# A change to a kernel

A Trainium2 kernel in Tile for eight cores. Each change is traced through the code before it is run; then its result is given, and at the end why.

## The inputs

From the reference program:

~~~python
D_MODEL = 1024
BATCH = 1
SEQ = 256
DEPTH = 1
DEC_BATCH = 1
DEC_SEQ = 512
PAST_LEN = 128
D_REC = 512
N_REC_HEADS = 8
REC_HEAD = D_REC // N_REC_HEADS
CONV_W = 4
CONV_LEFT = 2
LRU_C = 8.0
D_SGU = 512
N_SGU_HEADS = 8
SGU_HEAD = D_SGU // N_SGU_HEADS
CHUNK = 128
D_MIX = D_REC + D_SGU
D_IN = 2 * D_REC + 2 * D_SGU
N_GROUPS = 4
N_EXP_PER_GROUP = 4
N_EXPERTS = N_GROUPS * N_EXP_PER_GROUP
TOP_K = 2
D_EXPERT = 512
D_PLE = 256
EPS = 1e-6
kernel_name = "hymba_style_rglru_sgu_hiermoe_encoder"
~~~

The reference program's inputs, by name, type and shape, before any split over the cores:

~~~text
x_prompt: bfloat16 [1, 256, 1024]
x_sample: bfloat16 [1, 512, 1024]
p_prompt: bfloat16 [1, 1, 256, 256]
p_sample: bfloat16 [1, 1, 512, 256]
g_mix: bfloat16 [1, 1024]
w_in: bfloat16 [1, 1024, 2048]
conv_w: bfloat16 [1, 4, 512]
conv_b: bfloat16 [1, 512]
lru_w_a: bfloat16 [1, 2, 8, 64, 64]
lru_b_a: bfloat16 [1, 2, 512]
lru_w_x: bfloat16 [1, 2, 8, 64, 64]
lru_b_x: bfloat16 [1, 2, 512]
lru_lambda: bfloat16 [1, 2, 512]
sgu_ln_g: bfloat16 [1, 512]
sgu_ln_b: bfloat16 [1, 512]
sgu_w_s: bfloat16 [1, 8, 128, 128]
sgu_b_s: bfloat16 [1, 8, 128]
g_rec_out: bfloat16 [1, 512]
g_sgu_out: bfloat16 [1, 512]
w_out: bfloat16 [1, 1024, 1024]
g_ffn: bfloat16 [1, 1024]
w_router_group: bfloat16 [1, 1024, 4]
b_router_group: bfloat16 [1, 4]
w_router_expert: bfloat16 [1, 1024, 16]
b_router_expert: bfloat16 [1, 16]
w_exp_gate: bfloat16 [1, 16, 1024, 512]
w_exp_up: bfloat16 [1, 16, 1024, 512]
w_exp_down: bfloat16 [1, 16, 512, 1024]
g_ple: bfloat16 [1, 1024]
w_ple_gate: bfloat16 [1, 1024, 1024]
w_ple_proj: bfloat16 [1, 256, 1024]
g_final: bfloat16 [1024]
~~~

## The kernel

This version passes the check below.

~~~python
import concourse.bass as bass
import concourse.tile as tile
from concourse import mybir
from concourse.masks import make_identity
F32 = mybir.dt.float32
BF = mybir.dt.bfloat16
ALU = mybir.AluOpType
AF = mybir.ActivationFunctionType
AX = mybir.AxisListType
GROUPS = [list(range(8))]
EPS = 1e-6
W = 28
HW = W // 2
NS = 8 * W
def input_shard_spec():
    c8 = ("core_a", "core_b", "hbm")
    return {
        "p_prompt": (None, None, c8, None),
        "p_sample": (None, None, c8, None),
        "conv_w": (None, None, c8),
        "conv_b": (None, c8),
        "lru_w_a": (None, None, c8, None, None),
        "lru_b_a": (None, None, c8),
        "lru_w_x": (None, None, c8, None, None),
        "lru_b_x": (None, None, c8),
        "lru_lambda": (None, None, c8),
        "sgu_ln_g": (None, c8),
        "sgu_ln_b": (None, c8),
        "sgu_w_s": (None, c8, None, None),
        "sgu_b_s": (None, c8, None),
    }
def kernel(tc, ins, outs):
    nc = tc.nc
    from contextlib import ExitStack
    with ExitStack() as st:
        body(nc, tc, ins, outs, st)
def body(nc, tc, ins, outs, st):
    sb = st.enter_context(tc.sbuf_pool(name="sb", bufs=1))
    pp = st.enter_context(tc.psum_pool(name="ps", bufs=8))
    sgs = st.enter_context(tc.sbuf_pool(name="sgs", bufs=3))
    def ps(shape, dt=F32):
        return pp.tile(shape, dt, name="bank")
    shared = {"x_sb": "A", "fin_all": "A", "xT": "B", "z0": "B", "z1": "c1b", "zz1": "c1b", "zz2": "c2", "h": "c2",
              "tr": "c3", "hT": "c3", "ti": "c4", "y0": "c4", "av": "c5", "h2": "c5", "bv": "c6", "th": "c6",
              "dg": "c7", "vh": "c4b", "y1": "c7", "xs0": "c8", "xs1": "c6", "hg": "c9", "xr1": "c4b", "win": "c8", "junkV": "c9", "a2": "c10", "t": "c10"}
    def T(name, shape, dt=F32):
        return sb.tile(shape, dt, name=name, tag=shared.get(name, name))
    def dep(later, earlier):
        tc.add_manual_dep(later.ins, earlier.ins.name,
                          mybir.DependencyInfo(mybir.DependencyClass.Sync, mybir.DependencyReason.DATA))
    man = tc.manual_schedule()
    man.__enter__()
    x_sb = T("x_sb", [128, 6, 1024], BF)
    xs_v = ins["x_sample"][0].rearrange("(i p) d -> p i d", p=128)
    nc.sync.dma_start(x_sb[:, 0:2, :], ins["x_prompt"][0].rearrange("(i p) d -> p i d", p=128))
    nc.sync.dma_start(x_sb[:, 2:4, :], xs_v[:, 0:2, :])
    gmix = T("gmix", [128, 8], BF)
    nc.sync.dma_start(gmix[:], ins["g_mix"][0].rearrange("(k p) -> p k", p=128), allow_slow_non_contiguous=True)
    pid = nc.partition_id()
    win = T("win", [128, 8, 4, 64], BF)
    win_v = ins["w_in"][0].rearrange("(k p) n -> p k n", p=128)
    for slot, q in enumerate((0, 2, 1, 3)):
        nc.scalar.dma_start(win[:, :, slot], win_v[:, :, bass.ds(pid * 64 + q * 512, 64)])
    small = T("small", [128, 3], BF)
    ident = T("ident", [128, 128], BF)
    make_identity(nc, ident[:])
    cw = T("cw", [64, 4], BF)
    cb = T("cb", [128, 2], BF)
    cbv = ins["conv_b"][0].rearrange("(c o) -> c o", o=1)
    wa = T("wa", [128, 64], BF)
    wx = T("wx", [128, 64], BF)
    ws = T("ws", [128, 128], BF)
    lnb = T("lnb", [128, 64], BF)
    bs = T("bs", [1, 128], BF)
    nc.gpsimd.dma_start(small[:, 2:3], ins["lru_lambda"][0].rearrange("d (c o) -> (d c) o", o=1))
    nc.gpsimd.dma_start(ws[:], ins["sgu_w_s"][0, 0])
    nc.gpsimd.dma_start(lnb[:], ins["sgu_ln_b"][0:1, :].to_broadcast([128, 64]))
    nc.gpsimd.dma_start(bs[:], ins["sgu_b_s"][0])
    nc.gpsimd.dma_start(wa[:], ins["lru_w_a"][0, :, 0].rearrange("d i j -> (d i) j"))
    nc.gpsimd.dma_start(wx[:], ins["lru_w_x"][0, :, 0].rearrange("d i j -> (d i) j"))
    nc.gpsimd.dma_start(x_sb[:, 4:6, :], xs_v[:, 2:4, :])
    ones = T("ones", [128, 512], BF)
    nc.vector.memset(ones[:], 1.0)
    onesf = T("onesf", [128, 128])
    nc.vector.memset(onesf[:], 1.0)
    mhalf = T("mhalf", [128, 8])
    nc.vector.memset(mhalf[:], -0.5)
    zz1 = T("zz1", [128, 776], BF)
    nc.vector.memset(zz1[:, 0:2], 0.0)
    nc.vector.memset(zz1[:, 258:260], 0.0)
    nc.vector.memset(zz1[:, 772:773], 0.0)
    bind = T("bind", [128, 2], BF)
    nc.vector.memset(bind[:], 0.0)
    nc.vector.memset(bind[0:64, 0:1], 1.0)
    nc.vector.memset(bind[64:128, 1:2], 1.0)
    spe = T("spe", [128, 4])
    nc.scalar.activation(spe[:, 3:4], mhalf[:, 0:1], AF.Ln, scale=-2.0)
    def warm(n, rhs):
        pw = ps([128, rhs.shape[-1]])
        for i in range(n):
            nc.tensor.matmul(pw[:], ones[0:rhs.shape[0], 0:128], rhs, start=True, stop=True)
    warm(9, ones[:])
    epst = T("epst", [128, 1])
    nc.vector.memset(epst[:], EPS)
    euler = T("euler", [128, 1])
    nc.vector.memset(euler[:], 2.718281828459045)
    wout = T("wout", [128, 8, 1024], BF)
    wo_v = ins["w_out"][0].rearrange("(s r c) n -> s c r n", s=2, c=64)
    gcat = T("gcat", [128, 8], BF)
    xown = T("xown", [96, 1024], BF)
    p_sb = T("p_sb", [96, 256], BF)
    gffn = T("gffn", [96, 1024], BF)
    gple = T("gple", [96, 1024], BF)
    gfin = T("gfin", [96, 1024], BF)
    wr = T("wr", [128, 8, 20], BF)
    br = T("br", [96, 20], BF)
    w1 = T("w1", [128, 2, 8, 512], BF)
    w3 = T("w3", [128, 2, 8, 512], BF)
    w2 = T("w2", [128, 2, 4, 1024], BF)
    wproj = T("wproj", [128, 2, 1024], BF)
    wple = T("wple", [128, 8, 1024], BF)
    def load_expert(dst, src, e, parts=2, after=None):
        v = ins[src][0, bass.ds(pid * 2 + e, 1)].rearrange("o (k p) n -> p (o k) n", p=128)
        n = v.shape[1] // parts
        for i in range(parts):
            d = nc.sync.dma_start(dst[:, e, i * n:i * n + n], v[:, i * n:i * n + n])
            if after is not None:
                dep(d, after)
    xT = T("xT", [128, 8, 768], BF)
    ssq = T("ssq", [128, 6])
    rs = T("rs", [128, 6])
    junkA = T("junkA", [128, 1024], BF)
    junkV = T("junkV", [128, 1024], BF)
    dg = T("dg", [128, 6, 128])
    zz2 = T("zz2", [128, 768])
    g2 = T("g2", [128, 768], BF)
    gsq = T("gsq", [128, 768], BF)
    u = T("u", [128, 768], BF)
    vt = T("vt", [128, 6, 64], BF)
    stt = T("stt", [128, 12])
    spm = T("spm", [128, 1])
    cwf = T("cwf", [64, 4])
    cbf = T("cbf", [128, 2])
    dcw = T("dcw", [64, 4, 2, 64], BF)
    halfi = T("halfi", [128, 2, 64], BF)
    hb = T("hb", [128, 2])
    spr = T("spr", [128, 1])
    wsT = T("wsT", [128, 128], BF)
    B2 = T("B2", [128, 128])
    off = (2, 260, 516)
    seqs = ((0, 256, 2), (256, 512, 260))
    xc = T("xc", [128, 768], BF)
    tr = T("tr", [128, 768])
    ti = T("ti", [128, 768])
    av = T("av", [128, 768])
    a2 = T("a2", [128, 768])
    bv = T("bv", [128, 768])
    hh_ = T("hh_", [128, 768], BF)
    yT = T("yT", [128, 8, 96], BF)
    ysl = (yT[:, :, 0:32], yT[:, :, 32:96])
    p1, p2, pS = {}, {}, {}
    def rev(t0, n):
        return slice(t0 + n - 1, t0 - 1 if t0 else None, -1)
    def own(ap, n):
        return ap.rearrange("c (s f) -> c s f", s=8)
    def transpose_x(j):
        for i in (2 * j, 2 * j + 1):
            pt = ps([128, 8, 128], BF)
            for k in range(8):
                nc.tensor.transpose(pt[:, k, :], x_sb[:, i, k * 128:(k + 1) * 128], ident[:])
            ev = nc.vector.tensor_copy(xT[:, :, i * 128:(i + 1) * 128], pt[:])
        return ev
    def sumsq(i, dve=False):
        if dve:
            nc.vector.tensor_tensor_reduce(junkV[:], x_sb[:, i, :], x_sb[:, i, :], 1.0, 0.0, ALU.mult, ALU.add, ssq[:, i:i + 1])
        else:
            nc.scalar.activation(junkA[:], x_sb[:, i, :], AF.Square, accum_out=ssq[:, i:i + 1])
    def scale_rows(j):
        js = slice(2 * j, 2 * j + 2)
        nc.vector.tensor_scalar(ssq[:, js], ssq[:, js], 1.0 / 1024, EPS, ALU.mult, ALU.add)
        nc.gpsimd.tensor_tensor(rs[:, js], ssq[:, js], mhalf[:, 0:2], ALU.pow)
    def scale_mm(j):
        S = ps([128, 256])
        for ii in range(2):
            i = 2 * j + ii
            nc.vector.tensor_scalar(dg[:, i, :], ident[:], rs[:, i:i + 1], None, ALU.mult)
            nc.tensor.matmul(S[:, ii * 128:(ii + 1) * 128], onesf[:], dg[:, i, :], start=True, stop=True)
        Ss = T("Ss%d" % (j % 2), [128, 256])
        nc.scalar.copy(Ss[:], S[:])
        pS[j] = Ss
    def z_mm(j, m):
        p = ps([128, 256])
        for k in range(8):
            nc.tensor.matmul(p[:], win[:, k, 2 * m:2 * m + 2, :].rearrange("p q c -> p (q c)"),
                             xT[:, k, j * 256:(j + 1) * 256], start=k == 0, stop=k == 7)
        (p1, p2)[m][j] = p
    def z_out(j, m):
        if m:
            cs = slice(j * 256, (j + 1) * 256)
            nc.vector.tensor_tensor(zz2[:, cs], p2[j][:], pS[j][:], ALU.mult)
            nc.scalar.activation(g2[:, cs], zz2[:, cs], AF.Gelu_apprx_tanh)
            nc.gpsimd.tensor_tensor(gsq[64:128, cs], g2[64:128, cs], g2[64:128, cs], ALU.mult)
        else:
            nc.vector.tensor_tensor(zz1[:, off[j]:off[j] + 256], p1[j][:], pS[j][:], ALU.mult)
    def gelu_u(j):
        nc.scalar.activation(u[64:128, j * 256:(j + 1) * 256], zz1[64:128, off[j]:off[j] + 256], AF.Gelu_apprx_tanh)
    def stats_mm(j):
        pst = pstat[0]
        js = slice(2 * j, 2 * j + 2)
        pv = ps([128, 2, 64], BF)
        for ii in range(2):
            ts = slice((2 * j + ii) * 128, (2 * j + ii + 1) * 128)
            nc.tensor.transpose(pv[:, ii, :], g2[64:128, ts], ident[64:128, 64:128])
            nc.tensor.matmul(pst[:, 2 * j + ii:2 * j + ii + 1], g2[64:128, ts], ones[64:128, 0:1], start=True, stop=True)
        for ii in range(2):
            i = 2 * j + ii
            nc.tensor.matmul(pst[:, 6 + i:7 + i], gsq[64:128, i * 128:(i + 1) * 128], ones[64:128, 0:1], start=True, stop=True)
        return pv
    def conv(q, c0, c1):
        t0, n, o = seqs[q]
        m = c1 - c0
        pc = ps([128, m])
        for k in range(4):
            nc.tensor.matmul(pc[:], dcw[:, k].rearrange("p a c -> p (a c)"), zz1[0:64, o - 2 + c0 + k:o - 2 + c0 + k + m],
                             start=k == 0, stop=k == 3)
        nc.scalar.activation(xc[0:64, t0 + c0:t0 + c1], pc[0:64, :], AF.Identity, bias=cbf[0:64, 0:1])
        last = t0 + n - 1 - c1
        nc.vector.tensor_scalar(xc[64:128, t0 + n - 1 - c0:last if last >= 0 else None:-1], pc[64:128, :], cbf[64:128, 0:1], None, ALU.add)
    def gates(q):
        t0, n, o = seqs[q]
        s = slice(t0, t0 + n)
        for (dst, w, b) in ((tr, wa, 0), (ti, wx, 1)):
            pr = ps([128, n])
            nc.tensor.matmul(pr[0:64, :], w[0:64, :], xc[0:64, s], start=True, stop=True)
            nc.tensor.matmul(pr[64:128, :], w[64:128, :], xc[64:128, s], start=True, stop=True)
            nc.scalar.activation(dst[:, s], pr[:], AF.Tanh, bias=hb[:, b:b + 1], scale=0.5)
        nc.vector.scalar_tensor_tensor(bv[:, s], ti[:, s], 1.0, xc[:, s], ALU.add, ALU.mult)
    def decay(q):
        t0, n, o = seqs[q]
        s = slice(t0, t0 + n)
        nc.scalar.activation(av[:, s], tr[:, s], AF.Exp, bias=spm[:], scale=spm[:])
        nc.vector.scalar_tensor_tensor(a2[:, s], av[:, s], 1.0, av[:, s], ALU.min, ALU.mult)
        nc.vector.tensor_scalar(a2[:, s], a2[:, s], 1.0, None, ALU.min)
    def root(q):
        t0, n, o = seqs[q]
        s = slice(t0, t0 + n)
        nc.scalar.activation(a2[:, s], a2[:, s], AF.Sqrt, bias=1.0, scale=-1.0)
    def scan(q):
        t0, n, o = seqs[q]
        s = slice(t0, t0 + n)
        nc.vector.tensor_tensor(bv[:, s], bv[:, s], a2[:, s], ALU.mult)
        nc.vector.tensor_tensor_scan(hh_[:, s], av[:, s], bv[:, s], 0.0, ALU.mult, ALU.add)
        ph = ps([64, n])
        nc.tensor.matmul(ph[:], halfi[:, 0, :], hh_[:, s], start=True, stop=False)
        nc.tensor.matmul(ph[:], halfi[:, 1, :], hh_[:, rev(t0, n)], start=False, stop=True)
        return ph
    def rec_out(q, ph):
        t0, n, o = seqs[q]
        nc.vector.tensor_tensor(ysl[q][0:64], own(ph[:], n), own(g2[0:64, t0:t0 + n], n), ALU.mult)
    def win_scale(slot, eng):
        eng.tensor_tensor(win[:, :, slot], win[:, :, slot], gmix[:].unsqueeze(2).to_broadcast([128, 8, 64]), ALU.mult)
    def sgu_mm(q):
        t0, n, o = seqs[q]
        pm = ps([128, n])
        for i in range(n // 128):
            nc.tensor.matmul(pm[64:128, i * 128:(i + 1) * 128], vh[:, t0 // 128 + i, :], wsT[:], start=True, stop=True)
        return pm
    def sgu_out(q, pm):
        t0, n, o = seqs[q]
        s = slice(t0, t0 + n)
        nc.vector.scalar_tensor_tensor(sgt[64:128, s].rearrange("c (i t) -> c i t", t=128),
                                       pm[64:128, :].rearrange("c (i t) -> c i t", t=128), cbf[64:128, 1:2],
                                       B2[64:128, :].unsqueeze(1).to_broadcast([64, n // 128, 128]), ALU.mult, ALU.add)
        nc.gpsimd.tensor_tensor(ysl[q][64:128], own(sgt[64:128, s], n), own(u[64:128, s], n), ALU.mult)
    sgt = T("sgt", [128, 768], BF)
    vh = T("vh", [128, 6, 64], BF)
    def recurrence_constants():
        nc.vector.tensor_copy(cwf[:], cw[:])
        nc.vector.tensor_copy(cbf[:, 0:1], cb[:, 0:1])
        nc.vector.tensor_copy(cbf[64:128, 1:2], cb[64:128, 1:2])
        for k in range(4):
            nc.vector.tensor_scalar(dcw[:, k], ident[0:64, 0:64].unsqueeze(1).to_broadcast([64, 2, 64]), cwf[:, k:k + 1], None, ALU.mult)
    def recurrence_constants2():
        nc.vector.tensor_scalar(halfi[:].rearrange("p a c -> p (a c)"), ident[:], 0.5, None, ALU.mult)
        nc.vector.tensor_scalar(hb[:], small[:, 0:2], 0.5, None, ALU.mult)
        nc.vector.tensor_scalar(spr[:], small[:, 2:3], -1.0, 0.0, ALU.mult, ALU.max)
        nc.vector.tensor_tensor(spr[:], spr[:], spe[:, 2:3], ALU.add)
        nc.vector.tensor_scalar(spm[:], spr[:], -4.0, None, ALU.mult)
    ev = transpose_x(0)
    sumsq(0)
    sumsq(1)
    for j, k in ((0, "lru_b_a"), (1, "lru_b_x")):
        dep(nc.sync.dma_start(small[:, j:j + 1], ins[k][0].rearrange("d (c o) -> (d c) o", o=1)), ev)
    nc.sync.dma_start(cw[:], ins["conv_w"][0].rearrange("k c -> c k"), allow_slow_non_contiguous=True)
    nc.sync.dma_start(cb[0:64, 0:1], cbv)
    nc.sync.dma_start(cb[64:128, 0:1], cbv)
    nc.sync.dma_start(cb[64:128, 1:2], ins["sgu_ln_g"][0].rearrange("(c o) -> c o", o=1))
    for s_ in range(2):
        for hf in range(2):
            nc.sync.dma_start(wout[s_ * 64:s_ * 64 + 64, hf * 4:hf * 4 + 4], wo_v[s_][:, hf * 4:hf * 4 + 4])
    nc.sync.dma_start(gcat[0:64, :], ins["g_rec_out"][0].rearrange("(r c) -> c r", c=64), allow_slow_non_contiguous=True)
    nc.sync.dma_start(gcat[64:128, :], ins["g_sgu_out"][0].rearrange("(r c) -> c r", c=64), allow_slow_non_contiguous=True)
    load_expert(w1, "w_exp_gate", 0)
    scale_rows(0)
    transpose_x(1)
    warm(9, ones[:])
    win_scale(0, nc.vector)
    win_scale(1, nc.vector)
    sumsq(2)
    sumsq(3)
    z_mm(0, 0)
    scale_rows(1)
    nc.vector.scalar_tensor_tensor(spe[:, 0:1], small[:, 2:3], -1.0, small[:, 2:3], ALU.mult, ALU.min)
    nc.gpsimd.tensor_tensor(spe[:, 1:2], euler[:], spe[:, 0:1], ALU.pow)
    win_scale(2, nc.vector)
    win_scale(3, nc.vector)
    z_mm(1, 0)
    nc.scalar.activation(spe[:, 2:3], spe[:, 1:2], AF.Ln, bias=1.0)
    scale_mm(0)
    z_mm(0, 1)
    recurrence_constants()
    scale_mm(1)
    z_out(0, 0)
    sumsq(4)
    sumsq(5)
    transpose_x(2)
    z_out(1, 0)
    scale_rows(2)
    z_out(0, 1)
    z_mm(1, 1)
    z_mm(2, 1)
    z_out(1, 1)
    scale_mm(2)
    conv(0, 0, 256)
    z_mm(2, 0)
    recurrence_constants2()
    gelu_u(0)
    z_out(2, 1)
    conv(1, 0, 255)
    pstat = [ps([128, 12])]
    pv0 = stats_mm(0)
    pv1 = stats_mm(1)
    z_out(2, 0)
    gates(0)
    pv2 = stats_mm(2)
    nc.vector.tensor_copy(stt[:], pstat[0][:])
    st_all = T("st_all", [128, 8, 12])
    with tc.collective(replica_groups=GROUPS, shared_outs=[st_all[:]], sems=1) as cc:
        cc.remote_dma_broadcast_einops(st_all[:], stt[:], remote_sem=cc.sems[0], repeat="R p f -> S p R f")
        cc.wait_inc(cc.sems[0], 16, acquire=[st_all[:]])
    conv(1, 255, 512)
    gelu_u(1)
    gelu_u(2)
    gcf = T("gcf", [128, 8])
    nc.vector.tensor_copy(gcf[:], gcat[:])
    pws = ps([128, 128], BF)
    nc.tensor.transpose(pws[:], ws[:], ident[:])
    for j, pv in enumerate((pv0, pv1, pv2)):
        nc.vector.tensor_copy(vt[:, 2 * j:2 * j + 2, :], pv[:])
    nc.vector.tensor_copy(wsT[:], pws[:])
    warm(2, ones[:])
    sts = T("sts", [128, 12])
    got_stats = nc.vector.tensor_reduce(sts[:], st_all[:].rearrange("p r s -> p s r"), AX.X, ALU.add)
    nc.vector.tensor_scalar(sts[:], sts[:], 1.0 / 512, None, ALU.mult)
    var = T("var", [128, 6])
    nc.vector.tensor_tensor(var[:], sts[:, 0:6], sts[:, 0:6], ALU.mult)
    nc.vector.tensor_tensor(var[:], sts[:, 6:12], var[:], ALU.subtract)
    nc.vector.tensor_scalar(var[:], var[:], 0.0, EPS, ALU.max, ALU.add)
    rstd = T("rstd", [128, 6])
    nc.gpsimd.tensor_tensor(rstd[:], var[:], mhalf[:, 0:6], ALU.pow)
    gates(1)
    pB = ps([128, 128])
    nc.tensor.matmul(pB[64:128, :], lnb[:], wsT[:], start=True, stop=False)
    nc.tensor.matmul(pB[64:128, :], ones[0:1, 0:64], bs[:], start=False, stop=True)
    nc.vector.tensor_copy(B2[64:128, :], pB[64:128, :])
    for i in range(6):
        nc.vector.tensor_scalar(vh[:, i, :], vt[:, i, :], sts[:, i:i + 1], rstd[:, i:i + 1], ALU.subtract, ALU.mult)
    decay(1)
    decay(0)
    root(1)
    root(0)
    for r in range(5):
        nc.scalar.mul(wout[:, r], wout[:, r], gcf[:, r:r + 1])
    pm0 = sgu_mm(0)
    pm1 = sgu_mm(1)
    ph1 = scan(1)
    sgu_out(0, pm0)
    sgu_out(1, pm1)
    warm(4, ones[:])
    ph0 = scan(0)
    rec_out(1, ph1)
    rec_out(0, ph0)
    utri = T("utri", [96, 96], BF)
    nc.gpsimd.memset(utri[:], 0.0)
    nc.gpsimd.affine_select(out=utri[:], in_=utri[:], compare_op=ALU.is_ge, fill=1.0, base=0,
                            pattern=[[-1, 96]], channel_multiplier=1)
    iota1 = T("iota1", [96, W], BF)
    nc.gpsimd.iota(iota1[:], [[1, W]], base=1, channel_multiplier=0, allow_small_or_imprecise_dtypes=True)
    late = [(xown[0:32, :], ins["x_prompt"][0, bass.ds(pid * 32, 32), :]),
            (xown[32:96, :], ins["x_sample"][0, bass.ds(pid * 64, 64), :]),
            (gffn[:], ins["g_ffn"][0:1, :].to_broadcast([96, 1024])),
            (wr[:, :, 0:4], ins["w_router_group"][0].rearrange("(k p) e -> p k e", p=128)),
            (wr[:, :, 4:20], ins["w_router_expert"][0].rearrange("(k p) e -> p k e", p=128)),
            (br[:, 0:4], ins["b_router_group"][0:1, :].to_broadcast([96, 4])),
            (br[:, 4:20], ins["b_router_expert"][0:1, :].to_broadcast([96, 16])),
            (p_sb[0:32, :], ins["p_prompt"][0, 0]), (p_sb[32:96, :], ins["p_sample"][0, 0])]
    for (d_, s_) in late:
        dep(nc.sync.dma_start(d_, s_, allow_slow_non_contiguous=True), got_stats)
    dep(nc.sync.dma_start(wproj[:], ins["w_ple_proj"][0].rearrange("(k p) n -> p k n", p=128)), got_stats)
    load_expert(w3, "w_exp_up", 0, after=got_stats)
    mg = T("mg", [128, 8, 96], BF)
    with tc.collective(replica_groups=GROUPS, shared_outs=[mg[:]], sems=1) as cc:
        cc.remote_dma_broadcast_einops(mg[:], yT[:], remote_sem=cc.sems[0], rearrange="R P S F -> S P R F")
        cc.wait_inc(cc.sems[0], 16, acquire=[mg[:]])
    warm(7, yT[:].rearrange("p s f -> p (s f)")[:, 0:512])
    for r in range(5, 8):
        nc.vector.tensor_scalar(wout[:, r], wout[:, r], gcf[:, r:r + 1], None, ALU.mult)
    msq = T("msq", [128, 8, 96], BF)
    got_mg = nc.vector.tensor_tensor(msq[:], mg[:], mg[:], ALU.mult)
    load_expert(w2, "w_exp_down", 0, after=got_mg)
    load_expert(w1, "w_exp_gate", 1, after=got_mg)
    h = T("h", [96, 1024])
    hg = T("hg", [96, 1024], BF)
    hgT = T("hgT", [128, 8, 96], BF)
    sq1 = T("sq1", [96, 4])
    s2 = T("s2", [96, 2])
    pab = {}
    def wout_mm(n, lo, hi):
        ns = slice(n * 256, (n + 1) * 256)
        if lo == 0:
            pab[n] = (ps([96, 256]), ps([96, 256]))
        pa, pb = pab[n]
        for r in range(lo, hi):
            nc.tensor.matmul(pa[:], mg[0:64, r, :], wout[0:64, r, ns], start=r == 0, stop=r == 7)
            nc.tensor.matmul(pb[:], mg[64:128, r, :], wout[64:128, r, ns], start=r == 0, stop=r == 7)
    def h_out(n):
        ns = slice(n * 256, (n + 1) * 256)
        pa, pb = pab[n]
        nc.vector.scalar_tensor_tensor(h[:, ns], pa[:], s2[:, 0:1], xown[:, ns], ALU.mult, ALU.add)
        nc.vector.scalar_tensor_tensor(h[:, ns], pb[:], s2[:, 1:2], h[:, ns], ALU.mult, ALU.add)
        if n == 3:
            nc.vector.tensor_tensor(hg[:, 768:896], h[:, 768:896], gffn[:, 768:896], ALU.mult)
            nc.gpsimd.tensor_tensor(hg[:, 896:1024], h[:, 896:1024], gffn[:, 896:1024], ALU.mult)
        else:
            nc.gpsimd.tensor_tensor(hg[:, ns], h[:, ns], gffn[:, ns], ALU.mult)
        nc.scalar.activation(junkA[0:96, ns], h[:, ns], AF.Square, accum_out=sq1[:, n:n + 1])
    def hg_tr(n):
        pt = ps([128, 2, 96], BF)
        for k in range(2):
            nc.tensor.transpose(pt[:, k, :], hg[:, n * 256 + k * 128:n * 256 + (k + 1) * 128], ident[0:96, 0:96])
        nc.scalar.copy(hgT[:, 2 * n:2 * n + 2, :], pt[:])
    wout_mm(0, 0, 5)
    pss = ps([96, 2])
    for r in range(8):
        nc.tensor.matmul(pss[:], msq[:, r, :], bind[:], start=r == 0, stop=r == 7)
    sm = T("sm", [96, 2])
    nc.scalar.activation(sm[:], pss[:], AF.Sqrt, bias=epst[0:96, :], scale=1.0 / 512)
    nc.vector.reciprocal(s2[:], sm[:])
    wout_mm(0, 5, 8)
    h_out(0)
    wout_mm(1, 0, 8)
    h_out(1)
    wout_mm(2, 0, 8)
    hg_tr(0)
    h_out(2)
    wout_mm(3, 0, 8)
    hg_tr(1)
    h_out(3)
    pT = T("pT", [128, 2, 96], BF)
    ppt = ps([128, 2, 96], BF)
    for k in range(2):
        nc.tensor.transpose(ppt[:, k, :], p_sb[:, k * 128:(k + 1) * 128], ident[0:96, 0:96])
    hg_tr(2)
    nc.scalar.copy(pT[:], ppt[:])
    hg_tr(3)
    def rms(sq, nm):
        m = T("m" + nm, [96, 1])
        nc.vector.tensor_reduce(m[:], sq[:], AX.X, ALU.add)
        nc.vector.tensor_scalar(m[:], m[:], 1.0 / 1024, EPS, ALU.mult, ALU.add)
        r = T("r" + nm, [96, 1])
        nc.gpsimd.tensor_tensor(r[:], m[:], mhalf[0:96, 0:1], ALU.pow)
        return r
    r1 = rms(sq1, "f")
    pl = ps([96, 20])
    for k in range(8):
        nc.tensor.matmul(pl[:], hgT[:, k, :], wr[:, k, :], start=k == 0, stop=k == 7)
    lg = T("lg", [96, 20])
    nc.vector.scalar_tensor_tensor(lg[:], pl[:], r1[:], br[:], ALU.mult, ALU.add)
    t = T("t", [96, 1024], BF)
    nc.scalar.mul(t[:], hg[:], r1[:])
    gm = T("gm", [96, 2])
    nc.vector.tensor_reduce(gm[:, 0:1], lg[:, 0:4], AX.X, ALU.max)
    pen = T("pen", [96, 4])
    nc.vector.tensor_scalar(pen[:], lg[:, 0:4], gm[:, 0:1], -1e30, ALU.is_lt, ALU.mult)
    le = T("le", [96, 16])
    nc.vector.tensor_tensor(le[:].rearrange("p (g e) -> p g e", g=4), lg[:, 4:20].rearrange("p (g e) -> p g e", g=4),
                            pen[:].unsqueeze(2).to_broadcast([96, 4, 4]), ALU.add)
    m8 = T("m8", [96, 8])
    nc.vector.max(m8[:], le[:])
    mask = T("mask", [96, 16], BF)
    nc.vector.tensor_scalar(mask[:], le[:], m8[:, 1:2], None, ALU.is_ge)
    proj = T("proj", [96, 1024])
    pj = [ps([96, 512]) for n in range(2)]
    for n in range(2):
        for k in range(2):
            nc.tensor.matmul(pj[n][:], pT[:, k, :], wproj[:, k, n * 512:(n + 1) * 512], start=k == 0, stop=k == 1)
    ppos = ps([96, 16])
    nc.tensor.matmul(ppos[:], utri[:], mask[:], start=True, stop=True)
    posm = T("posm", [96, 8, 2], BF)
    nc.vector.scalar_tensor_tensor(posm[:].rearrange("p d e -> p (d e)"), ppos[:], 1.0, mask[:], ALU.add, ALU.mult)
    warm(3, ones[:])
    P = T("P", [96, 2, 8, W], BF)
    for e in range(2):
        nc.vector.tensor_tensor(P[:, e], iota1[:].unsqueeze(1).to_broadcast([96, 8, W]),
                                posm[:, :, e:e + 1].to_broadcast([96, 8, W]), ALU.is_equal)
    for n in range(2):
        nc.scalar.mul(proj[:, n * 512:(n + 1) * 512], pj[n][:], 0.5)
    xr = [T("xr%d" % e, [128, 2, 8, 4, W], BF) for e in range(2)]
    with tc.collective(replica_groups=GROUPS, shared_outs=[xr[0][:], xr[1][:]], sems=3) as cc:
        for e in range(2):
            xs = T("xs%d" % e, [128, 2, 8, 4, W], BF)
            for kk in range(4):
                pg = ps([128, 2, 8, W])
                for k in range(2):
                    nc.tensor.matmul(pg[:, k].rearrange("p d w -> p (d w)"), t[:, (2 * kk + k) * 128:(2 * kk + k + 1) * 128],
                                     P[:, e].rearrange("p d w -> p (d w)"), start=True, stop=True)
                ev = nc.vector.tensor_copy if kk % 2 else nc.scalar.copy
                k2 = 2 * (kk % 2)
                ev(xs[:, kk // 2, :, k2:k2 + 2, :].rearrange("p d k w -> p k d w"), pg[:])
                if kk % 2:
                    cc.remote_dma_broadcast_einops(xr[e][:, kk // 2].rearrange("p r k w -> p r (k w)"),
                                                   xs[:, kk // 2].rearrange("p r k w -> p r (k w)"),
                                                   remote_sem=cc.sems[kk // 2 if e == 0 else 2], rearrange="R P S F -> S P R F")
        cc.wait_inc(cc.sems[0], 16, acquire=[xr[0][:, 0]])
        cc.wait_inc(cc.sems[1], 16, acquire=[xr[0][:, 1]])
        cc.wait_inc(cc.sems[2], 32, acquire=[xr[1][:]])
    nc.vector.tensor_scalar(gm[:, 1:2], gm[:, 0:1], -1.0, None, ALU.mult)
    nm1 = T("nm1", [96, 1])
    nc.vector.tensor_scalar(nm1[:], m8[:, 0:1], -1.0, None, ALU.mult)
    ge = T("ge", [96, 4])
    gs = T("gs", [96, 1])
    nc.scalar.activation(ge[:], lg[:, 0:4], AF.Exp, bias=gm[:, 1:2], accum_out=gs[:])
    ex = T("ex", [96, 16])
    nc.scalar.activation(ex[:], le[:], AF.Exp, bias=nm1[:])
    sx = T("sx", [96, 16])
    es = T("es", [96, 1])
    nc.vector.scalar_tensor_tensor(sx[:], le[:], m8[:, 1:2], ex[:], ALU.is_ge, ALU.mult, accum_out=es[:])
    den = T("den", [96, 1])
    nc.vector.tensor_tensor(den[:], es[:], gs[:], ALU.mult)
    nc.vector.reciprocal(den[:], den[:])
    gate = T("gate", [96, 8, 2], BF)
    nc.vector.tensor_scalar(gate[:].rearrange("p r e -> p (r e)"), sx[:], den[:], None, ALU.mult)
    ovg = T("ovg", [96, 16])
    nc.vector.scalar_tensor_tensor(ovg[:], posm[:].rearrange("p d e -> p (d e)"), float(W),
                                   gate[:].rearrange("p d e -> p (d e)"), ALU.is_gt, ALU.mult)
    pcnt = ps([1, 16])
    nc.tensor.matmul(pcnt[:], ones[0:96, 0:1], mask[:], start=True, stop=True)
    cntf = T("cntf", [1, 1])
    nc.vector.tensor_reduce(cntf[:], pcnt[:], AX.X, ALU.max)
    cnti = T("cnti", [1, 1], mybir.dt.int32)
    nc.vector.tensor_copy(cnti[:], cntf[:])
    Pg = T("Pg", [96, 2, 2, 8, HW], BF)
    PTg = T("PTg", [8 * HW, 4, 96], BF)
    for e in range(2):
        for a in range(2):
            nc.vector.tensor_tensor(Pg[:, e, a], P[:, e, :, a * HW:(a + 1) * HW], gate[:, :, e:e + 1].to_broadcast([96, 8, HW]), ALU.mult)
    hT = T("hT", [128, 2, 4, NS], BF)
    z = [T("z%d" % e, [8 * HW, 2, 2, 512], BF) for e in range(2)]
    y = [T("y%d" % e, [8 * HW, 2, 2, 512], BF) for e in range(2)]
    first = [None]
    def gate_up(e):
        xv = [xr[e][:, k // 4, :, k % 4].rearrange("p r (a b) -> p a r b", a=2) for k in range(8)]
        for m in range(4):
            pgu = ps([128, 2, NS])
            ms_ = slice(m * 128, (m + 1) * 128)
            for j, w in enumerate((w1, w3)):
                for k in range(8):
                    mm = nc.tensor.matmul(pgu[:, j, :].rearrange("p (a r b) -> p a r b", a=2, r=8), w[:, e, k, ms_], xv[k],
                                          start=k == 0, stop=k == 7)
                    first[0] = first[0] or mm
            sg = sgs.tile([128, NS], BF, name="sg")
            nc.scalar.activation(sg[:], pgu[:, 0, :], AF.Silu)
            nc.vector.tensor_tensor(hT[:, e, m, :], sg[:], pgu[:, 1, :], ALU.mult)
    def down(e, n):
        for a in range(2):
            py = ps([8 * HW, 512])
            for m in range(4):
                nc.tensor.matmul(py[:], hT[:, e, m, a * 8 * HW:(a + 1) * 8 * HW], w2[:, e, m, n * 512:(n + 1) * 512],
                                 start=m == 0, stop=m == 3)
            ev = nc.vector.tensor_copy if a else nc.scalar.copy
            ev(y[e][:, n, a], py[:])
    def send(cc, e, n, sem):
        cc.remote_dma_broadcast_einops(z[e][:, n].rearrange("p a f -> p (a f)"), y[e][:, n].rearrange("p a f -> p (a f)"),
                                       remote_sem=sem, rearrange="R (S w) f -> S (R w) f")
    warm(4, t[:, 0:512])
    gate_up(0)
    load_expert(w3, "w_exp_up", 1, after=first[0])
    load_expert(w2, "w_exp_down", 1, after=first[0])
    for hf in range(4):
        nc.sync.dma_start(wple[:, 2 * hf:2 * hf + 2], ins["w_ple_gate"][0].rearrange("(k p) n -> p k n", p=128)[:, 2 * hf:2 * hf + 2])
    nc.sync.dma_start(gple[:], ins["g_ple"][0:1, :].to_broadcast([96, 1024]))
    nc.sync.dma_start(gfin[:], ins["g_final"].rearrange("(o n) -> o n", o=1).to_broadcast([96, 1024]))
    ptg = ps([8 * HW, 4, 96], BF)
    for e in range(2):
        for a in range(2):
            nc.tensor.transpose(ptg[:, 2 * e + a, :], Pg[:, e, a].rearrange("p d b -> p (d b)"), ident[0:96, 0:96])
    nc.vector.tensor_copy(PTg[:], ptg[:])
    with tc.collective(replica_groups=GROUPS, shared_outs=[z[0][:]], sems=1) as cc:
        for n in range(2):
            down(0, n)
            send(cc, 0, n, cc.sems[0])
        cc.wait_inc(cc.sems[0], 32, acquire=[z[0][:]])
    gate_up(1)
    with tc.collective(replica_groups=GROUPS, shared_outs=[z[1][:]], sems=2) as cc:
        for n in range(2):
            down(1, n)
            send(cc, 1, n, cc.sems[n])
        for n in range(2):
            cc.wait_inc(cc.sems[n], 16, acquire=[z[1][:, n]])
    count = nc.values_load(cnti[0:1, 0:1], min_val=0, max_val=96)
    with tc.If(count > W):
        tT = T("tT", [128, 8, 96], BF)
        ptt = ps([128, 8, 96], BF)
        for k in range(8):
            nc.tensor.transpose(ptt[:, k, :], t[:, k * 128:(k + 1) * 128], ident[0:96, 0:96])
        nc.vector.tensor_copy(tT[:], ptt[:])
        hTf = T("hTf", [128, 4, 96], BF)
        sgf = T("sgf", [128, 96], BF)
        ovt = T("ovt", [96, 16])
        with tc.For_i(0, 16, 1) as ex_:
            for (dst, src) in ((w1, "w_exp_gate"), (w3, "w_exp_up"), (w2, "w_exp_down")):
                nc.sync.dma_start(dst[:, 0], ins[src][0, bass.ds(ex_, 1)].rearrange("o (k p) n -> p (o k) n", p=128))
            for m in range(4):
                pf = [ps([128, 96]) for j in range(2)]
                for j, w in enumerate((w1, w3)):
                    for k in range(8):
                        nc.tensor.matmul(pf[j][:], w[:, 0, k, m * 128:(m + 1) * 128], tT[:, k, :], start=k == 0, stop=k == 7)
                nc.scalar.activation(sgf[:], pf[0][:], AF.Silu)
                nc.vector.tensor_tensor(hTf[:, m, :], sgf[:], pf[1][:], ALU.mult)
            for n in range(2):
                pd = ps([96, 512])
                for m in range(4):
                    nc.tensor.matmul(pd[:], hTf[:, m, :], w2[:, 0, m, n * 512:(n + 1) * 512], start=m == 0, stop=m == 3)
                nc.vector.scalar_tensor_tensor(h[:, n * 512:(n + 1) * 512], pd[:], ovg[:, 0:1], h[:, n * 512:(n + 1) * 512], ALU.mult, ALU.add)
            nc.vector.tensor_copy(ovt[:], ovg[:])
            nc.vector.tensor_copy(ovg[:, 0:15], ovt[:, 1:16])
    h2 = T("h2", [96, 1024])
    t2 = T("t2", [96, 1024], BF)
    t2T = T("t2T", [128, 8, 96], BF)
    sq2 = T("sq2", [96, 4])
    pc0 = [ps([96, 512]) for n in range(2)]
    def combine(e, n):
        for a in range(2):
            nc.tensor.matmul(pc0[n][:], PTg[:, 2 * e + a, :], z[e][:, n, a], start=(e == 0 and a == 0), stop=(e == 1 and a == 1))
    combine(0, 0)
    combine(0, 1)
    pq = [ps([96, 512]) for n in range(2)]
    def h2_out(q):
        qs = slice(q * 256, (q + 1) * 256)
        nc.vector.tensor_tensor(h2[:, qs], h[:, qs], pc0[q // 2][:, (q % 2) * 256:(q % 2 + 1) * 256], ALU.add)
        nc.vector.tensor_tensor(t2[:, qs], h2[:, qs], gple[:, qs], ALU.mult)
        nc.scalar.activation(junkA[0:96, qs], h2[:, qs], AF.Square, accum_out=sq2[:, q:q + 1])
    def t2_tr(q):
        pt = ps([128, 2, 96], BF)
        for k in range(2):
            nc.tensor.transpose(pt[:, k, :], t2[:, q * 256 + k * 128:q * 256 + (k + 1) * 128], ident[0:96, 0:96])
        nc.scalar.copy(t2T[:, 2 * q:2 * q + 2, :], pt[:])
    def ple_mm(n, k0, k1):
        for k in range(k0, k1):
            nc.tensor.matmul(pq[n][:], t2T[:, k, :], wple[:, k, n * 512:(n + 1) * 512], start=k == 0, stop=k == 7)
    combine(1, 0)
    h2_out(0)
    h2_out(1)
    warm(3, ones[:, 0:256])
    t2_tr(0)
    t2_tr(1)
    combine(1, 1)
    h2_out(2)
    h2_out(3)
    ple_mm(0, 0, 4)
    t2_tr(2)
    ple_mm(1, 0, 4)
    t2_tr(3)
    ple_mm(0, 4, 8)
    ple_mm(1, 4, 8)
    r2 = rms(sq2, "p")
    r2h = T("r2h", [96, 1])
    nc.vector.tensor_scalar(r2h[:], r2[:], 0.5, None, ALU.mult)
    th = T("th", [96, 1024])
    sq3 = T("sq3", [96, 4])
    fin = T("fin", [96, 4, 256], BF)
    fin_all = T("fin_all", [96, 8, 1024], BF)
    r_all = T("r_all", [96, 8])
    with tc.collective(replica_groups=GROUPS, shared_outs=[fin_all[:], r_all[:]], sems=2) as cc:
        qsl = [slice(q * 256, (q + 1) * 256) for q in range(4)]
        for q in range(4):
            qs = qsl[q]
            nc.scalar.activation(th[:, qs], pq[q // 2][:, (q % 2) * 256:(q % 2 + 1) * 256], AF.Tanh, scale=r2h[:])
            nc.vector.scalar_tensor_tensor(th[:, qs], th[:, qs], 1.0, proj[:, qs], ALU.add, ALU.mult)
            nc.vector.tensor_tensor(h2[:, qs], h2[:, qs], th[:, qs], ALU.add)
            (nc.vector if q == 3 else nc.gpsimd).tensor_tensor(fin[:, q], h2[:, qs], gfin[:, qs], ALU.mult)
            cc.remote_dma_broadcast_einops(fin_all[:, :, qs], fin[:, q], remote_sem=cc.sems[0], repeat="R p f -> S p R f")
            if q:
                nc.scalar.activation(junkA[0:96, qsl[q - 1]], h2[:, qsl[q - 1]], AF.Square, accum_out=sq3[:, q - 1:q])
        nc.scalar.activation(junkA[0:96, qsl[3]], h2[:, qsl[3]], AF.Square, accum_out=sq3[:, 3:4])
        r3 = rms(sq3, "o")
        cc.remote_dma_broadcast_einops(r_all[:], r3[:], remote_sem=cc.sems[1], repeat="R p f -> S p (R f)")
        cc.wait_inc(cc.sems[0], 64, acquire=[fin_all[:]])
        cc.wait_inc(cc.sems[1], 16, acquire=[r_all[:]])
    o0 = outs[0][0].rearrange("(r p) d -> p r d", p=32)
    o1 = outs[1][0].rearrange("(r p) d -> p r d", p=64)
    for (r0, n) in ((0, 1), (1, 1), (2, 2), (4, 2), (6, 2)):
        for r in range(r0, r0 + n):
            nc.vector.tensor_scalar(fin_all[:, r], fin_all[:, r], r_all[:, r:r + 1], None, ALU.mult)
        nc.sync.dma_start(o1[:, r0:r0 + n], fin_all[32:96, r0:r0 + n])
        nc.scalar.dma_start(o0[:, r0:r0 + n], fin_all[0:32, r0:r0 + n])
    man.__exit__(None, None, None)
~~~

## The check

Each version is built for the chip and then run in the instruction-level simulator with its race detector on. The run must end, and the outputs must be finite and agree with the reference within bounds. A version can fail by a data race, a semaphore race, a deadlock, NaN or inf, wrong values, a read of memory that it has not written, or a refusal by the build. The simulator fills memory that was never written with NaN and refuses most reads of bytes that still belong to an earlier tile. Tile gives a tile its slot at its first write; tiles of one tag take their slots in the order in which the code first writes them, while other ready work may be reordered; a deadlock over slots is found when the kernel is built.

## Change 1, to the kernel above

~~~diff
--- before.py
+++ after.py
@@ -9,7 +9,7 @@
 AX = mybir.AxisListType
 GROUPS = [list(range(8))]
 EPS = 1e-6
-W = 28
+W = 14
 HW = W // 2
 NS = 8 * W
 def input_shard_spec():
@@ -508,11 +508,17 @@
     nc.tensor.matmul(ppos[:], utri[:], mask[:], start=True, stop=True)
     posm = T("posm", [96, 8, 2], BF)
     nc.vector.scalar_tensor_tensor(posm[:].rearrange("p d e -> p (d e)"), ppos[:], 1.0, mask[:], ALU.add, ALU.mult)
+    pcnt = ps([1, 16])
+    nc.tensor.matmul(pcnt[:], ones[0:96, 0:1], mask[:], start=True, stop=True)
     warm(3, ones[:])
     P = T("P", [96, 2, 8, W], BF)
     for e in range(2):
         nc.vector.tensor_tensor(P[:, e], iota1[:].unsqueeze(1).to_broadcast([96, 8, W]),
                                 posm[:, :, e:e + 1].to_broadcast([96, 8, W]), ALU.is_equal)
+    cntf = T("cntf", [1, 1])
+    nc.vector.tensor_reduce(cntf[:], pcnt[:], AX.X, ALU.max)
+    cnti = T("cnti", [1, 1], mybir.dt.int32)
+    nc.vector.tensor_copy(cnti[:], cntf[:])
     for n in range(2):
         nc.scalar.mul(proj[:, n * 512:(n + 1) * 512], pj[n][:], 0.5)
     xr = [T("xr%d" % e, [128, 2, 8, 4, W], BF) for e in range(2)]
@@ -534,6 +540,7 @@
         cc.wait_inc(cc.sems[0], 16, acquire=[xr[0][:, 0]])
         cc.wait_inc(cc.sems[1], 16, acquire=[xr[0][:, 1]])
         cc.wait_inc(cc.sems[2], 32, acquire=[xr[1][:]])
+    count = nc.values_load(cnti[0:1, 0:1], min_val=0, max_val=96)
     nc.vector.tensor_scalar(gm[:, 1:2], gm[:, 0:1], -1.0, None, ALU.mult)
     nm1 = T("nm1", [96, 1])
     nc.vector.tensor_scalar(nm1[:], m8[:, 0:1], -1.0, None, ALU.mult)
@@ -553,12 +560,6 @@
     ovg = T("ovg", [96, 16])
     nc.vector.scalar_tensor_tensor(ovg[:], posm[:].rearrange("p d e -> p (d e)"), float(W),
                                    gate[:].rearrange("p d e -> p (d e)"), ALU.is_gt, ALU.mult)
-    pcnt = ps([1, 16])
-    nc.tensor.matmul(pcnt[:], ones[0:96, 0:1], mask[:], start=True, stop=True)
-    cntf = T("cntf", [1, 1])
-    nc.vector.tensor_reduce(cntf[:], pcnt[:], AX.X, ALU.max)
-    cnti = T("cnti", [1, 1], mybir.dt.int32)
-    nc.vector.tensor_copy(cnti[:], cntf[:])
     Pg = T("Pg", [96, 2, 2, 8, HW], BF)
     PTg = T("PTg", [8 * HW, 4, 96], BF)
     for e in range(2):
@@ -617,7 +618,12 @@
             send(cc, 1, n, cc.sems[n])
         for n in range(2):
             cc.wait_inc(cc.sems[n], 16, acquire=[z[1][:, n]])
-    count = nc.values_load(cnti[0:1, 0:1], min_val=0, max_val=96)
+    pc0 = [ps([96, 512]) for n in range(2)]
+    def combine(e, n):
+        for a in range(2):
+            nc.tensor.matmul(pc0[n][:], PTg[:, 2 * e + a, :], z[e][:, n, a], start=(e == 0 and a == 0), stop=(e == 1 and a == 1))
+    combine(0, 0)
+    combine(0, 1)
     with tc.If(count > W):
         tT = T("tT", [128, 8, 96], BF)
         ptt = ps([128, 8, 96], BF)
@@ -648,12 +654,6 @@
     t2 = T("t2", [96, 1024], BF)
     t2T = T("t2T", [128, 8, 96], BF)
     sq2 = T("sq2", [96, 4])
-    pc0 = [ps([96, 512]) for n in range(2)]
-    def combine(e, n):
-        for a in range(2):
-            nc.tensor.matmul(pc0[n][:], PTg[:, 2 * e + a, :], z[e][:, n, a], start=(e == 0 and a == 0), stop=(e == 1 and a == 1))
-    combine(0, 0)
-    combine(0, 1)
     pq = [ps([96, 512]) for n in range(2)]
     def h2_out(q):
         qs = slice(q * 256, (q + 1) * 256)
~~~

### Trace

1. Hunks in order:
 - `W = 28` becomes 14, so HW=7 and NS=112. It resizes iota1, P, xs, xr, Pg, PTg, hT, z, y, pg, pgu, py and the threshold `float(W)`.
 - pcnt moves ahead of `warm(3, ones[:])`; cntf and cnti move ahead of the pj scaling.
 - `values_load` moves to just after the xr collective.
 - pc0 and `combine(0, *)` move ahead of `tc.If(count > W)`; their old copies go.

2. Shapes at W=14. pg `[128, 2, 8, W]` is 224 fp32, 896 bytes, one bank. pgu `[128, 2, NS]` is also 896 bytes, and its j=0 group ends before j=1 starts, so a bank-wide bit clear destroys no partial sum. py is `[56, 512]`, exactly 2 KiB. `hT[:, e, m, a*56:(a+1)*56]` gives M=56. PTg is `[56, 4, 96]` and `z[e][:, n, a]` is `[56, 512]`, so combine contracts K=56 on both sides.

3. Does an odd HW break an operand? xv for a=1 starts 7 bf16 in, 14 bytes: a multiple of the element size, which the Trainium skill's SBUF page accepts. The ptg transposes write 96 two-byte columns per block, 192 bytes, even and word-aligned, so no pairing spills. The 56 is their partition count. Closed.

4. Exchange: `R (S w) f -> S (R w) f` on 56 rows gives w=7: destination S takes rows 7S..7S+6, and sender R lands at 7R; last rows 49..55. All 56 rows of z are written by eight senders. The waits stay 32 for z0 and 16 per n for z1. Could 7 rows change the increment? By the DMA page, fewer participating engines have their missing increments supplied by the issuing sequencer for local HWDGE. How the remote helper forms its 16 is not printed. No printed line ties it to w.

5. Moved counter. mask is written by `is_ge` before the pcnt matmul; ones has 96 rows available. PSUM slots then: pj0, pj1, ppos, pcnt, warm: five of eight. pcnt is drained by `tensor_reduce(cntf[:], pcnt[:]...)`, and pj by the following muls, before the pg tiles need more. cnti is written on Vector before `values_load`. Its own tag has no later writer, so the early load sees the final count.

6. Is the conditional now reached? Two picks for 96 tokens over 16 experts average 12, so a maximum above 14 is very likely on some core. The body must therefore be right. Take ranks 1, 14, 15: utri fills 1 where j>p, so ppos counts earlier tokens and posm is 1-based. Rank 14 matches iota1's last entry; rank 15 matches none and passes `is_gt 14`. Each token-expert pair is served exactly once.

7. Body by hand. Trip 0 loads expert 0 into slot 0 of w1, w3, w2, whose earlier users precede it; it adds `pd*ovg[:, 0:1]` to h, then shifts. Trip 7 sees original column 7; trip 15 sees column 15. Column order d*2+e equals the expert number. t stays live in c10, since a2 finished much earlier. h is read by h2_out only afterwards. The body holds no collective, so differing branch choices across cores leave no peer-side step inside it.

8. PSUM across the block. pc0[0] and pc0[1] are first written before the If and read after it, so two banks stay held. The body writes ptt, then eight pf and two pd per trip. Would the ninth tile demand pc0's bank? Slots come from a free pool and six remain. pf pairs are released by Silu and the product, pd by the add into h. At most a few are live, so progress does not need pc0 released.

9. Does the body damage the open accumulation? Its start flags clear bits in their own banks only, and pc0's two banks are not handed out. `combine(1, n)` then accumulates with start false onto set bits. combine(0, *) reads PTg, copied from ptg earlier, and z0, acquired by `wait_inc(cc.sems[0], 32...)`. Nothing rewrites z0 before combine.

10. Weighing: rank arithmetic, tile sizes and moved reads all close. The riskiest new access is pc0 held open over the likely-taken loop; the free-slot allocation with six remaining banks closes it. Residual risks are a slot deadlock at build if allocation were stricter, and the remote helper's handling of seven rows. The forecast is a pass.

Verdict before the run: it passes the check (chance of passing: 66 in 100).

### Result

The version deadlocked.

~~~text
concourse.bass_interp.DeadlockException: Deadlock detected!
Tile bank_1120 (needed by I-1118, BassTileConditionalBlock from kernel.py::627) is waiting for a slot of tag 'bank' (without tag= or offset=, a tile's tag is its name) of pool 'ps' (bufs=8); only 2 of that tag's slots are held (by bank_1112, bank_1113), but this control-flow block can't start until as many are free as its body uses.
If the tiles on a line above must be live at the same time, raise bufs= for their tag or give some of them another tag.
Core 0, ins I-1248, InstMatmult from kernel.py::624 deadlocked waiting for instruction I-1118, BassTileConditionalBlock from kernel.py::627 to start in instruction I-1248
Core 0, ins I-1249, InstMatmult from kernel.py::624 deadlocked waiting for instruction I-1248, InstMatmult from kernel.py::624 to start in instruction I-1249
Core 0, ins I-1250, InstTensorTensor from kernel.py::660 deadlocked waiting for instruction I-1249, InstMatmult from kernel.py::624 to complete in instruction I-1250
Core 0, ins I-1250, InstTensorTensor from kernel.py::660 deadlocked waiting for instruction I-1233, InstTensorScalarPtr from kernel.py::650 to complete in instruction I-1250
Core 0, ins I-1250, InstTensorTensor from kernel.py::660 deadlocked waiting for instruction I-1118, BassTileConditionalBlock from kernel.py::627 to start in instruction I-1250
Core 0, ins I-1251, InstTensorTensor from kernel.py::661 deadlocked waiting for instruction I-1250, InstTensorTensor from kernel.py::660 to complete in instruction I-1251
Core 0, ins I-1252, InstActivation from kernel.py::662 deadlocked waiting for instruction I-1250, InstTensorTensor from kernel.py::660 to complete in instruction I-1252
Core 0, ins I-1252, InstActivation from kernel.py::662 deadlocked waiting for instruction I-1118, BassTileConditionalBlock from kernel.py::627 to start in instruction I-1252
[cut]
~~~

## Trying a fix

The message says that `bank_1120`, likely `ptt`, waits for a slot of `ps`: `bank_1112` and `bank_1113` hold two, and block I-1118 cannot start until as many slots are free as its body uses. The two are `pc0`, first written by the moved `combine(0, 0)` and `combine(0, 1)`. They must outlive the `If`, since `h2_out` reads them after it. Six of eight slots remain. The body makes eleven tiles: `ptt`, four `pf` pairs and two `pd`, so it likely claims all eight slots. I-1248 on line 624 waits for the block, yet `pc0` is released only after I-1248's sum is read. One repair is to bring the body to six slots with `combine(0, *)` kept early. One `pf` pair and one `pd` per trip leave four body tiles. More slots would not do, because PSUM has eight banks.

~~~diff
--- before.py
+++ after.py
@@ -637,6 +637,6 @@
             for (dst, src) in ((w1, "w_exp_gate"), (w3, "w_exp_up"), (w2, "w_exp_down")):
                 nc.sync.dma_start(dst[:, 0], ins[src][0, bass.ds(ex_, 1)].rearrange("o (k p) n -> p (o k) n", p=128))
+            pf = [ps([128, 96]) for j in range(2)]
             for m in range(4):
-                pf = [ps([128, 96]) for j in range(2)]
                 for j, w in enumerate((w1, w3)):
                     for k in range(8):
@@ -644,6 +644,6 @@
                 nc.scalar.activation(sgf[:], pf[0][:], AF.Silu)
                 nc.vector.tensor_tensor(hTf[:, m, :], sgf[:], pf[1][:], ALU.mult)
+            pd = ps([96, 512])
             for n in range(2):
-                pd = ps([96, 512])
                 for m in range(4):
                     nc.tensor.matmul(pd[:], hTf[:, m, :], w2[:, 0, m, n * 512:(n + 1) * 512], start=m == 0, stop=m == 3)
~~~

The body now names `ptt`, two `pf` and one `pd`: four slots against six free, so the block can start beside `pc0` under either a peak or a total count. Each reused bank is rewritten only after Silu, the product or the add into `h` has read it, an order that Tile supplies. The new risk is small. The build stopped first, so the overflow loop, now probably taken, and the seven-row exchange remain untested. Chance of passing: 79 in 100.

The patched version passed the check.

The run confirms that the body, cut to `ptt`, one `pf` pair and one `pd`, starts beside the held `pc0`; the patched version was not run on a chip. It cures the fault for the check and keeps the whole change. Given up is overlap inside the body: each `pf` or `pd` bank must be read before its next group. Neither hunk ran alone; by count, the `pf` hunk might suffice, with five tiles.

## Why change 1 failed

The deciding rule comes from the message: a control-flow block "can't start until as many are free as its body uses". Slots held across the block are not available to it. The exact demand is not printed, but six free slots were too few for the old body, and eight were enough in the kernel that passed. There `pc0` was first written after the block, so no `bank` tile was live across it.

On a chip. The build stops while the instructions are being ordered, so no program exists and nothing reaches a chip.

The trace in hindsight. Step 8 went wrong. It counted `ptt`, "eight pf and two pd per trip", saw six free slots, and then closed on "progress does not need pc0 released" because only a few tiles are live at once. That assumes body tiles take slots one by one as at top level. Tile schedules everything inside an `If` as one discrete unit, and the block is admitted only with its slots free together. With `combine(0, *)` kept early, what can shrink is the number of slots the body uses, and the patched version does that.

Step 9's "pc0's two banks are not handed out" holds, and is exactly what left the block short. Step 10 repeated the error in "the free-slot allocation with six remaining banks closes it" and named a slot deadlock only as a residual risk. Step 6's question whether the branch is likely taken does not bear on this deadlock: the block is built either way, and the patched version passes with `W = 14` kept.

Step 4 left the seven-row increment open. These `rearrange=` pushes add 2 per sender, 16 per send, whatever the row count.

To carry over. When a tile's first write comes before a control-flow block such as a `tc.If`, its last read comes after it and the body does not use it, add its slots to those the block's body uses under the same tag. The block starts as a unit, so where the tile has to stay live across the block, that sum must fit in `bufs`, even if few body tiles are live at once. The old body has eleven tiles and starts with eight slots free. If the tile has to stay live across the block, reuse tiles inside the body until the sum fits.
